# A change to a kernel

A Trainium2 kernel in Tile. Each change is traced through the code before it is run; then its result is given, and at the end why.

## The inputs

From the reference program:

~~~python
D_MODEL = 1024
BATCH = 1
SEQ = 512
DEPTH = 2
N_Q_HEADS = 8
N_KV_HEADS = 2
HEAD_DIM = 64
ATTN_WIDTH = N_Q_HEADS * HEAD_DIM
KV_WIDTH = N_KV_HEADS * HEAD_DIM
WINDOW = 128
ATTN_BLOCK = 128
GMLP_GROUPS = 4
GMLP_GROUP_DIM = 128
GMLP_WIDTH = GMLP_GROUPS * GMLP_GROUP_DIM
CHUNK = 128
SPLITS = (ATTN_WIDTH, KV_WIDTH, KV_WIDTH, ATTN_WIDTH,
          GMLP_WIDTH, GMLP_WIDTH, GMLP_WIDTH, D_MODEL, D_MODEL)
IN_WIDTH = sum(SPLITS)
ALPHA = (2 * DEPTH) ** 0.25
BETA = (8 * DEPTH) ** -0.25
LN_EPS = 1e-5
NSA_HEADS = 8
NSA_GROUPS = 2
NSA_HPG = NSA_HEADS // NSA_GROUPS
CMP_LEN = 32
CMP_STRIDE = 16
CMP_HIDDEN = 256
SEL_BLK = 64
N_SEL = 16
WINDOW_2 = 512
DSA_HEADS = 8
DSA_KV_RANK = 128
IDX_HEADS = 8
IDX_DIM = 64
DSA_TOPK = 256
DIFF_HEADS = 8
DIFF_DIM = 64
D_FF = 4 * D_MODEL
NUM_BUCKETS = 32
MAX_DISTANCE = 128
REL_HEADS = NSA_HEADS + DSA_HEADS
QBLK = 128
N_EVEN = (DEPTH + 1) // 2
N_ODD = DEPTH // 2
ALPHA_2 = (2 * DEPTH) ** 0.25
BETA_2 = (8 * DEPTH) ** -0.25
def setup_inputs(seed=0):
    out = dict(first_inputs(seed))
    for name, value in second_inputs(seed + 1).items():
        if name != "x":
            out[name + "_2"] = value
    return out
def setup_inputs(seed=0):
    import zlib
    import numpy as np
    out = dict(_drawn_inputs(seed))
    spreads = {}
    factors = {'b_in': 8.0,
     'attn_sinks': 8.0,
     'gmlp_ln_g': 8.0,
     'gmlp_ln_b': 8.0,
     'w_spatial': 2.811,
     'b_spatial': 8.0,
     'ada_b_2': 3.633,
     'nsa_pe_k_2': 8.0,
     'nsa_w1_k_2': 3.494,
     'nsa_w2_k_2': 3.588,
     'dsa_kv_norm_2': 8.0,
     'diff_subln_2': 8.0}
    for name, (base, spread) in spreads.items():
        noise = np.random.default_rng([zlib.crc32(name.encode()), seed]).standard_normal(out[name].shape)
        drawn = base * np.exp(spread * noise) if base else spread * noise
        out[name] = __import__('jax').numpy.asarray(drawn.astype(out[name].dtype))
    for name, factor in factors.items():
        out[name] = (out[name] * factor).astype(out[name].dtype)
    return out
~~~

## The kernel

This version passes the check below. Parts that the changes do not touch are left out, as marked.

~~~python
import math
from contextlib import ExitStack
from types import SimpleNamespace
import numpy as np
import concourse.bass as bass
from concourse import mybir
from concourse.masks import make_identity
F32 = mybir.dt.float32
F32R = mybir.dt.float32r
BF16 = mybir.dt.bfloat16
AF = mybir.ActivationFunctionType
ALU = mybir.AluOpType
AX = mybir.AxisListType
PSUM = bass.MemoryType.PSUM
DRAM = bass.MemoryType.DRAM
P = 128
S = 512
NT = S // P
D = 1024
KD = D // P
ALPHA = 4.0 ** 0.25
EPS = 1e-5
NEG = 1e30
def _c(a):
    return np.ascontiguousarray(a)
def fpack(w):
    k, c = w.shape
    return _c(w.reshape(k // P, P, c // P, P).transpose(2, 1, 0, 3).reshape(c // P, P, k))
def bpack(wa, wg):
    def one(w):
        return w.reshape(4, P, -1, P).transpose(2, 1, 0, 3).reshape(-1, P, 512)
    return _c(np.concatenate([one(wa), one(wg)], 2))
def tpack(w, n=512):
    k, c = w.shape
    return _c(w.reshape(k // 256, 2, P, c // n, n).transpose(3, 0, 2, 1, 4).reshape(-1, P, 2 * n))
def cols(v):
    v = v.reshape(-1, P)
    return _c(v.T)
# ... lines 39 to 48 left out
        gates = np.concatenate([np.arange(P) + P * c + b for c in range(8) for b in (2816, 3840)])
# ... lines 50 to 79 left out
    ik = w[:, 2456:2520]
# ... lines 81 to 103 left out
def bucket_table():
    n = np.arange(640) - 127
    nf = np.maximum(n, 1).astype(np.float32)
    large = 16 + (np.log(nf / np.float32(16)) / np.float32(math.log(8)) * np.float32(16)).astype(np.int32)
    b = np.where(n < 16, n, np.minimum(large, 31))
    t = np.zeros((33, 640), np.float32)
    t[:32] = (np.arange(32)[:, None] == b) & (n >= 0)
    t[32] = np.where(n < 0, NEG, 0.0)
    return t
class Ctx:
    def __init__(g, ctx, tc, A):
        nc = tc.nc
        g.tc, g.nc, g.A = tc, nc, A
        pool = lambda name, bufs, **k: ctx.enter_context(tc.tile_pool(name=name, bufs=bufs, **k))
        g.const = pool("const", 1)
        g.xp = pool("xp", 1)
        g.rawp = pool("raw", RAW)
        g.k8p = pool("k8", 12)
        g.t2p = pool("t2", 20)
        g.sm = pool("sm", 2)
        g.dr = pool("dr", 1, space=DRAM)
        g.psp = pool("ps", 8, space=PSUM)
        g.sides, g.pend = [], []
        g.plan, g.taken, g.raws, g.parts = [], 0, {}, {}
    def psum(g):
        return g.psp.tile([P, 512], F32, tag="ps", name="ps")
    def t2(g, shape=(P, 512), dtype=F32, name="t2"):
        return g.t2p.tile(list(shape), dtype, tag="t2", name=name)
    def k8(g, shape, dtype=F32, name="k8"):
        return g.k8p.tile(list(shape), dtype, tag="k8", name=name)
    def small(g, shape, name, bufs=2):
        return g.sm.tile([P] + list(shape), F32, tag=name, name=name, bufs=bufs)
    def _load(g, j):
        if j < len(g.plan) and j not in g.raws:
            ap, whole = g.plan[j]
            n = ap.shape[-1]
            r = g.rawp.tile([P, 1024], F32, tag="raw", name="raw")
            g.nc.sync.dma_start(r[:, :n], ap)
            g.raws[j] = (r, n, whole)
    def _split(g, j):
        if j < len(g.plan) and j not in g.parts:
            g._load(j)
            r, n, whole = g.raws[j]
            if whole:
                g.parts[j] = r
                return
            t = g.k8([P, 2, 1024], F32R, name="hl")
            g.nc.scalar.copy(t[:, 0, :n], r[:, :n])
            g.nc.vector.tensor_tensor(t[:, 1, :n], r[:, :n], t[:, 0, :n].bitcast(F32), op=ALU.subtract)
            g.parts[j] = t
    def take(g, ap, ahead=2):
        j = g.taken
        want = g.plan[j][0]
        assert (want.tensor.name, want.offset) == (ap.tensor.name, ap.offset), (j, want, ap)
        g.taken += 1
        for i in range(j, j + ahead + 1):
            g._split(i)
        for i in range(j, j + ahead + RAW):
            g._load(i)
        g.raws.pop(j)
        return g.parts.pop(j)
    def prefetch(g, n):
        g._split(g.taken + n)
    def spawn(g, gen, rate):
        s = [gen, rate, 0.0]
        g.sides.append(s)
        return s
    def tick(g, cost):
        for s in list(g.sides):
            s[2] = min(s[2] + cost * s[1], 4.0)
            while s[2] > 0:
                c = next(s[0], None)
                if c is None:
                    g.sides.remove(s)
                    break
                if c is BLOCKED:
                    s[2] = 0.0
                    break
                s[2] -= c
    def until(g, s, done):
        while s in g.sides and not done():
            if next(s[0], None) is None:
                g.sides.remove(s)
    def join(g, s, also=0.0):
        while s in g.sides:
            c = next(s[0], None)
            if c is None:
                g.sides.remove(s)
                break
            assert c is not BLOCKED
            if also:
                others = [o for o in g.sides if o is not s]
                keep, g.sides = g.sides, others
                g.tick(c * also)
                g.sides = [o for o in keep if o is s or o in g.sides]
RAW = 4
BLOCKED = "blocked"
MM = 0.216
class Later:
    def __init__(self):
        self.n, self.ev = 0, {}
    def at(self, delay, fn):
        self.ev.setdefault(self.n + delay, []).append((delay, fn))
    def step(self):
        c = 0.05
        todo = self.ev.pop(self.n, [])
        i = 0
        while i < len(todo):
            c += todo[i][1]() or 0.0
            todo += self.ev.pop(self.n, [])
            i += 1
        self.n += 1
        return c
    def run(self, units):
        for u in units:
            if u is BLOCKED:
                yield self.step() if self.ev else BLOCKED
                continue
            self.at(0, lambda: u(self))
            yield self.step()
        while self.ev:
            yield self.step()
def m3(g, out, ah, al, bh, bl, start, stop):
    mm = g.nc.tensor.matmul
    mm(out, ah, bh, start=start, stop=False)
    mm(out, ah, bl, start=False, stop=False)
    mm(out, al, bh, start=False, stop=stop)
def group(g, w, x, kc=KD, base=0, ps=None, cols=slice(0, S), xk=None):
    ps = g.psum() if ps is None else ps
    w4 = w[:, :, base:base + kc * P].rearrange("p a (k m) -> p a k m", k=kc)
    xk = xk or (lambda k: (x[:, 0, k], x[:, 1, k]))
    for k in range(kc):
        xh, xl = xk(k)
        m3(g, ps[:, cols], w4[:, 0, k], w4[:, 1, k], xh[:, cols], xl[:, cols], k == 0, k == kc - 1)
        if k % 2:
            g.tick(6 * MM * (cols.stop - cols.start) / S)
    return ps
def first_groups(g, aps, x, evacs):
    ws, pss = [], [g.psum() for _ in aps]
    for j, ap in enumerate(aps):
        ws.append(g.take(ap, 1))
        group(g, ws[j], x, ps=pss[j], cols=slice(0, 256))
        if g.pend:
            g.pend.pop(0)()
    while g.pend:
        g.pend.pop(0)()
    for j in range(len(aps)):
        group(g, ws[j], x, ps=pss[j], cols=slice(256, 512))
        evacs[j](pss[j])
def starting_groups(g, aps, x, evacs, feed):
    feed(0)
    ws, pss = [g.take(ap, 0) for ap in aps], [g.psum() for _ in aps]
    for k2 in range(KD // 2):
        if k2:
            feed(k2)
        for w, ps in zip(ws, pss):
            w4 = w.rearrange("p a (k m) -> p a k m", k=KD)
            for k in (2 * k2, 2 * k2 + 1):
                m3(g, ps, w4[:, 0, k], w4[:, 1, k], x[:, 0, k], x[:, 1, k], k == 0, k == KD - 1)
    for ps, ev in zip(pss, evacs):
        ev(ps)
def tout(g, w, lhs, evac, n=512, first=0, stride=None):
    nch = KD // 2
    stride = stride or nch
    for h in range(w.shape[0] // stride):
        acc = [g.psum()[:, :n] for _ in range(NT)]
        for c in range(nch):
            wt = g.take(w[h * stride + first + c])
            for t in range(NT):
                tstep(g, wt, lhs, acc[t], c, t, n)
        for t in range(NT):
            evac(t, h, acc[t])
def tstep(g, wt, lhs, acc, c, t, n=512):
    w4 = wt[:, :, :2 * n].rearrange("p a (k m) -> p a k m", k=2)
    for k in range(2):
        lh, ll = lhs(t, 2 * c + k)
        m3(g, acc, lh, ll, w4[:, 0, k], w4[:, 1, k], 2 * c + k == 0, 2 * c + k == KD - 1)
    g.tick(6 * MM * n / 512)
# ... lines 282 to 308 left out
def rstd_of(g, var, n=1, mult=None):
    nc = g.nc
    e = g.small([n], "e")
    if mult is None:
        nc.gpsimd.tensor_scalar(e, var, EPS, None, op0=ALU.add)
    else:
        nc.gpsimd.tensor_scalar(e, var, mult, EPS, op0=ALU.mult, op1=ALU.add)
    r = g.small([n], "rs")
    nc.gpsimd.tensor_tensor(r, e, g.mhalf.to_broadcast([P, n]), op=ALU.pow)
    return r
def row(g, dram):
    t = [g.t2(name="row") for _ in range(2)]
    for h in range(2):
        g.nc.sync.dma_start(t[h], dram[h * 512:(h + 1) * 512].partition_broadcast(P))
    return t
class Norm:
    def __init__(n, g, x, cols, grow, brow, out=None):
        n.g, n.x, n.cols, n.grow, n.brow, n.out = g, x, cols, grow, brow, out
        n.st, n.xn = {}, {}
        n.xT = None if out is not None else g.xp.tile([P, 2, KD, S], F32R, tag="xT", name="xT")
    def stats(n, t, h):
        if h == 0:
            n.st[t] = n.g.small([2, 6], "st", bufs=5)
        n.g.nc.vector.bn_stats(n.st[t][:, h], n.x[:, t, h * 512:(h + 1) * 512])
# ... lines 333 to 366 left out
    def residual(n):
        if n.out is not None:
            return
        g, nc = n.g, n.g.nc
        for t in range(NT):
            for h in range(2):
                s = slice(h * 512, (h + 1) * 512)
                nc.gpsimd.tensor_tensor(n.xn[t][h], n.xn[t][h], n.grow[h], op=ALU.mult)
                nc.gpsimd.tensor_tensor(n.x[:, t, s], n.xn[t][h], n.brow[h], op=ALU.add)
def ln_rows(g, gd, bd, add=None):
    nc = g.nc
    gr, br = row(g, gd), row(g, bd)
    for h in range(2):
        nc.gpsimd.tensor_scalar(gr[h], gr[h], ALPHA, None, op0=ALU.mult)
        nc.gpsimd.tensor_scalar(br[h], br[h], ALPHA, None, op0=ALU.mult)
    if add is not None:
        a = row(g, add)
        for h in range(2):
            nc.gpsimd.tensor_tensor(br[h], br[h], a[h], op=ALU.add)
    return gr, br
def ln_cols(g, dram):
    t = g.small([2, 8], "lncol")
    g.nc.sync.dma_start(t, dram)
    return t[:, 0], t[:, 1]
def mod_cols(g, gb, sh, sc):
    nc = g.nc
    t = g.small([2, 8], "modc")
    nc.vector.scalar_tensor_tensor(t[:, 0], sc, 1.0, gb[0], op0=ALU.add, op1=ALU.mult)
    nc.vector.scalar_tensor_tensor(t[:, 1], sc, 1.0, gb[1], op0=ALU.add, op1=ALU.mult)
    nc.vector.tensor_tensor(t[:, 1], t[:, 1], sh, op=ALU.add)
    return t[:, 0], t[:, 1]
def softmax(g, ps, w, bias, nm, sm, first=1e25, p=None):
    nc = g.nc
    p = g.t2(name="p")[:, :w] if p is None else p
    nc.vector.tensor_tensor_reduce(out=p, in0=ps, in1=bias, scale=1.0, scalar=first, op0=ALU.add, op1=ALU.min,
                                   accum_out=nm)
    nc.scalar.activation(p, p, AF.Exp, bias=nm, scale=-1.0, accum_out=sm)
    return p
def by_key(g, blocks, act):
    nc = g.nc
    tp = g.psum()
    for b, p in enumerate(blocks):
        nc.tensor.transpose(tp[:, b * P:(b + 1) * P], p, g.ident)
    w = len(blocks) * P
    pT = g.t2(name="pT")
    (nc.scalar.copy if act else nc.vector.tensor_copy)(pT[:, :w], tp[:, :w])
    return pT
def to_features(g, o, hi, lo, col=None):
    nc = g.nc
    ps = g.psum()
    for t in range(NT):
        nc.tensor.transpose(ps[:, t * P:(t + 1) * P], o[:, t], g.ident)
    if col is None:
        nc.scalar.copy(hi, ps)
        nc.vector.tensor_tensor(lo, ps, hi.bitcast(F32), op=ALU.subtract)
    else:
        nc.scalar.activation(hi, ps, AF.Copy, scale=col)
        nc.vector.scalar_tensor_tensor(lo, ps, col, hi.bitcast(F32), op0=ALU.mult, op1=ALU.subtract)
    return 4 * 0.06
def two_parts(g, hi, lo, src):
    g.nc.scalar.copy(hi, src)
    g.nc.vector.tensor_tensor(lo, src, hi.bitcast(F32), op=ALU.subtract)
LOOK = 3
def plan1(A, l):
    wf = A["b1_wf"][l]
    f = lambda *js: [(wf[j], False) for j in js]
    t = lambda w: [(w[j], False) for j in range(w.shape[0])]
    out = f(0, 1, 2, 4, 3, 5) + t(A["b1_wv"][l]) + f(*range(6, 18))
    for c in range(8):
        out += (f(18, 19, 20, 21) if c == 0 else f(18 + 2 * c, 19 + 2 * c) if c > 1 else []) + [(A["b1_wb"][l, c], False)]
    return out + t(A["b1_wo"][l])
def block1_layer(g, l, x, xT, rows, cols, feed=None, begin=None):
    nc, A = g.nc, g.A
    wf = A["b1_wf"][l]
    nf = wf.shape[0]
    bcol = g.small([nf], "bcol")
    nc.sync.dma_start(bcol, A["b1_bcol"][l])
    hcol = g.small([nf], "hcol")
    nc.gpsimd.tensor_scalar(hcol, bcol, 0.5, None, op0=ALU.mult)
    kT, vt = g.t2(name="kT"), g.t2(name="v")
    v = vt.rearrange("p (t c) -> p t c", t=NT)
    q = g.k8([P, 4, S], name="q")
    def ev_k(ps):
        nc.vector.tensor_scalar(kT, ps, bcol[:, 0:1], None, op0=ALU.add)
    def ev_q(c, j):
        return lambda ps: nc.vector.tensor_scalar(q[:, c], ps, bcol[:, j:j + 1], -0.125, op0=ALU.add, op1=ALU.mult)
# ... lines 453 to 459 left out
    sink = g.small([8], "sink")
    nc.sync.dma_start(sink, A["b1_sink"][l].partition_broadcast(P))
    nsink = g.small([8], "nsink")
    nc.gpsimd.tensor_scalar(nsink, sink, -1.0, None, op0=ALU.mult)
    w = g.take(wf[3]).rearrange("p a (k m) -> p a k m", k=KD)
    ps = g.psum()
    for t in range(NT):
        s = slice(t * P, (t + 1) * P)
        for k in range(KD):
            m3(g, ps[:, s], xT[:, 0, k, s], xT[:, 1, k, s], w[:, 0, k], w[:, 1, k], k == 0, k == KD - 1)
        g.tick(6 * MM)
    nc.vector.tensor_tensor(vt, ps, brow[1], op=ALU.add)
    ev_q(3, 5)(group(g, g.take(wf[5]), xT))
    vg = g.k8([P, NT, 512], name="vg")
    als = [alibi(g, 0), alibi(g, 1)]
    def ev_vg(t, h, ps):
        nc.vector.tensor_tensor(vg[:, t], ps, brow[0], op=ALU.add)
        nc.scalar.activation(vg[:, t], vg[:, t], AF.Gelu)
    tout(g, A["b1_wv"][l], by_token(xT), ev_vg)
    u = g.k8([P, 4, S], name="u")
    for c in range(4):
        ps = group(g, g.take(wf[6 + c]), xT)
        nc.scalar.activation(u[:, c], ps, AF.Gelu, bias=bcol[:, 6 + c:7 + c])
    y = {}
    attn = g.spawn(Later().run(attend1(g, q, kT, v, sink, nsink, y, als)), 0.45)
    def silu_group(dst, j):
        ps = group(g, g.take(wf[j]), xT)
        th = g.t2(name="th")
        nc.scalar.activation(th, ps, AF.Tanh, bias=hcol[:, j:j + 1], scale=0.5)
        nc.vector.tensor_scalar(dst, ps, bcol[:, j:j + 1], 0.5, op0=ALU.add, op1=ALU.mult)
        nc.vector.scalar_tensor_tensor(dst, th, 1.0, dst, op0=ALU.add, op1=ALU.mult)
    ws = g.t2((P, 4, P), name="ws")
    nc.sync.dma_start(ws, A["b1_ws"][l])
    nc.gpsimd.affine_select(out=ws, in_=ws, pattern=[[0, 4], [1, P]], compare_op=ALU.is_ge, fill=0.0,
                            base=0, channel_multiplier=-1)
    bs = g.t2((P, 4, P), name="bs")
    nc.sync.dma_start(bs.rearrange("p a b -> p (a b)"), A["b1_bs"][l].partition_broadcast(P))
    def vnorm():
        for t in range(NT):
            st = g.small([6], "vst")
            nc.vector.bn_stats(st, vg[:, t])
            mv = g.small([2], "mv")
            nc.vector.bn_aggr(mv, st)
            r = rstd_of(g, mv[:, 1:2])
            nc.vector.tensor_scalar(vg[:, t], vg[:, t], mv[:, 0:1], r, op0=ALU.subtract, op1=ALU.mult)
            nc.gpsimd.tensor_tensor(vg[:, t], vg[:, t], gln[0], op=ALU.mult)
            nc.gpsimd.tensor_tensor(vg[:, t], vg[:, t], gln[1], op=ALU.add)
            yield 1.0
    vn = g.spawn(vnorm(), 0.3)
# ... lines 509 to 513 left out
    def mix(c):
        nc.gpsimd.tensor_tensor(u[:, c], u[:, c], zg[:, c], op=ALU.mult)
        ps = g.psum()
        for t in range(NT):
            nc.tensor.matmul(ps[:, t * P:(t + 1) * P], vg[:, t, c * P:(c + 1) * P], ws[:, c], start=True, stop=True)
        m = zg[:, c].rearrange("p (t c) -> p t c", t=NT)
        nc.vector.tensor_tensor(m, ps.rearrange("p (t c) -> p t c", t=NT), bs[:, c:c + 1, :].to_broadcast([P, NT, P]), op=ALU.add)
        nc.vector.tensor_tensor(zg[:, c], zg[:, c], u[:, c], op=ALU.mult)
        two_parts(g, yg[c // 2][:, 0, c % 2], yg[c // 2][:, 1, c % 2], zg[:, c])
# ... lines 523 to 530 left out
    def attn_out(c):
        ps = g.psum()
        for t in range(NT):
            nc.tensor.transpose(ps[:, t * P:(t + 1) * P], y[c][:, t], g.ident)
        nc.vector.tensor_tensor(za[:, c], ps, za[:, c], op=ALU.mult)
        two_parts(g, ya[c // 2][:, 0, c % 2], ya[c // 2][:, 1, c % 2], za[:, c])
    def merge(c, th, w):
        if c % 2 == 0:
            mg.append(g.k8([P, 2, 2, S], F32R, name="mg"))
        for b, yy in enumerate((ya, yg)):
            ps = group(g, w, None, 4, 512 * b, xk=lambda k: (yy[k // 2][:, 0, k % 2], yy[k // 2][:, 1, k % 2]))
            nc.vector.scalar_tensor_tensor(th[b], th[b], 1.0, ps, op0=ALU.add, op1=ALU.mult)
        nc.gpsimd.tensor_tensor(th[0], th[0], th[1], op=ALU.add)
        hi, lo = mg[c // 2][:, 0, c % 2], mg[c // 2][:, 1, c % 2]
        nc.scalar.activation(hi, th[0], AF.Copy, scale=0.5)
        nc.vector.scalar_tensor_tensor(lo, th[0], 0.5, hi.bitcast(F32), op0=ALU.mult, op1=ALU.subtract)
    def gate(c, b):
        j = 18 + 2 * c + b
        ps = group(g, g.take(wf[j]), xT)
        s = g.t2(name="th")
        nc.scalar.activation(s, ps, AF.Tanh, bias=hcol[:, j:j + 1], scale=0.5)
        return s
# ... lines 553 to 566 left out
    def ev(t, h, ps):
        nc.vector.tensor_tensor(x[:, t, h * 512:(h + 1) * 512], x[:, t, h * 512:(h + 1) * 512], ps, op=ALU.add)
        norm.stats(t, h)
    tout_norm(g, A["b1_wo"][l], by_token4(mg), ev, norm)
    return norm.xT
def alibi(g, c):
    nc = g.nc
    al = g.t2((P, 2, 2 * P), name="al")
    for a in range(2):
        nc.sync.dma_start(al[:, a], g.A["c_alibi"])
        nc.gpsimd.tensor_scalar(al[:, a], al[:, a], 2.0 ** -(c + 4 * a + 1), None, op0=ALU.mult)
    return al
def attend1(g, q, kT, v, sink, nsink, y, als):
    nc = g.nc
    for c in range(4):
        if c < 2:
            als.append(alibi(g, c + 2))
        st = SimpleNamespace(nm=g.small([NT, 2], "nm"), sums=g.small([NT, 2], "sums"), pv=g.psum())
        for t in range(NT):
            yield lambda pl: unit1(g, pl, c, t, q, kT, v, sink, nsink, y, als[c], st)
def unit1(g, pl, c, t, q, kT, v, sink, nsink, y, al, st):
    nc = g.nc
    nb = 2 if t else 1
# ... lines 590 to 600 left out
    def s2():
        pT = by_key(g, [p[:, a, b * P:(b + 1) * P] for a in range(2) for b in range(nb)], t % 2)
        pl.at(1, lambda: s3(pT))
        return 2 * nb * 0.06
# ... lines 605 to 624 left out
def start(g):
    nc, A = g.nc, g.A
    g.ident = g.const.tile([P, P], F32, name="ident")
    make_identity(nc, g.ident)
    g.identb = g.const.tile([P, P], BF16, name="identb")
    nc.gpsimd.tensor_copy(g.identb, g.ident)
    g.mhalf = g.const.tile([P, 1], F32, name="mhalf")
    nc.gpsimd.memset(g.mhalf, -0.5)
    xT = g.xp.tile([P, 2, KD, S], F32R, tag="xT", name="xT")
# ... lines 634 to 639 left out
    def feed(k):
        k2 = slice(2 * k, 2 * k + 2)
        nc.scalar.copy(xT[:, 0, k2], raw[k])
        nc.vector.tensor_tensor(xT[:, 1, k2], raw[k], xT[:, 0, k2].bitcast(F32), op=ALU.subtract)
    return xT, feed
def residual0(g, x):
    nc, A = g.nc, g.A
    for t in range(NT):
        nc.sync.dma_start(x[:, t], A["x"][:, t])
    b = row(g, A["b1_rows"][0, 0])
    for t in range(NT):
        for h in range(2):
            s = slice(h * 512, (h + 1) * 512)
            nc.gpsimd.tensor_scalar(x[:, t, s], x[:, t, s], ALPHA, None, op0=ALU.mult)
            nc.gpsimd.tensor_tensor(x[:, t, s], x[:, t, s], b[h], op=ALU.add)
def ada_start(g):
    nc, A = g.nc, g.A
    c = g.const.tile([P, 8], F32, name="cact")
    nc.sync.dma_start(c, A["c_col"])
    th = g.const.tile([P, 8], F32, name="cth")
    nc.scalar.activation(th, c, AF.Tanh, scale=0.5)
    nc.vector.tensor_scalar(th, th, 1.0, 0.5, op0=ALU.add, op1=ALU.mult)
    nc.vector.tensor_tensor(c, c, th, op=ALU.mult)
    g.cact = c
    g.ones = g.const.tile([P, 1], F32, name="ones")
    nc.gpsimd.memset(g.ones, 1.0)
    g.adab = g.const.tile([P, 2, 48], F32, name="adab")
    nc.sync.dma_start(g.adab, A["ada_bcol"])
    g.adac = g.const.tile([P, 2, 4, 8], F32, name="adac")
    g.grow = {(l, i): g.dr.tile([1, D], F32, name=f"grow{l}{i}") for l in range(2) for i in range(2)}
def ada(g, l):
    nc, A = g.nc, g.A
    def load(n):
        j, k = divmod(n, KD)
        r = g.t2(name="adar")
        nc.sync.dma_start(r, A["ada_w"][l, k * P:(k + 1) * P, j * 512:(j + 1) * 512])
        return r
    rs = [load(0), load(1)]
    for j in range(12):
# ... lines 679 to 693 left out
        ps = g.psum()
# ... lines 695 to 704 left out
        yield 1.0
def modulations(g, done):
    yield from bias_vectors(g)
    yield from ada(g, 0)
    done.add(True)
    yield from ada(g, 1)
def bias_vectors(g):
    nc, A = g.nc, g.A
    w = g.const.tile([33, 16], F32, name="rb")
    nc.gpsimd.memset(w[32:33], 1.0)
    nc.sync.dma_start(w[0:32], A["rel_bias"])
    g.bvec = g.dr.tile([16, 640], F32, name="bvec")
# ... lines 717 to 730 left out
def bias_tile(g, h):
    t = g.t2(name="bt")
    src = bass.AP(tensor=g.bvec.tensor, offset=g.bvec.offset + h * 640, ap=[[1, P], [1, 512]])
    g.nc.sync.dma_start(t, src)
    return t
def bias_cols(t, first, n, step=1):
    c = t[:, 511 - first:512 - first]
    return bass.AP(tensor=c.tensor, offset=c.offset, ap=[list(c.ap[0]), [-step, n]])
def plan_even(A):
    f = lambda *js: [(A["ev_wf"][j], False) for j in js]
    t = lambda w, whole=False: [(w[j], whole) for j in range(w.shape[0])]
    return (f(0, 1, 2, 3) + t(A["ev_wt"]) + t(A["nsa_w1k"], True) + t(A["nsa_w1v"], True) + f(4, 5, 6, 10, 7, 11, 8, 12, 9, 13, 14, 15, 16)
            + t(A["ev_wo"]))
def by_token4(parts):
    return lambda t, k: tuple(parts[k // 2][:, i, k % 2, t * P:(t + 1) * P] for i in range(2))
def by_token(xT):
    return lambda t, k: (xT[:, 0, k, t * P:(t + 1) * P], xT[:, 1, k, t * P:(t + 1) * P])
def even_mixer(g, xT):
    nc, A = g.nc, g.A
    wf = A["ev_wf"]
    vv = g.k8([P, 4, 512], name="vv")
    ks, kw = vv[:, 0], vv[:, 1]
    vs, vw = vv[:, 2].rearrange("p (t c) -> p t c", t=NT), vv[:, 3].rearrange("p (t c) -> p t c", t=NT)
    blocks = {}
    def ev_c(s):
        def ev(ps):
            blocks[s] = blocks_of(g, ps, s)
        return ev
# ... lines 759 to 761 left out
    gates = g.small([NT, 8, 3], "gates", 1)
    iw = g.small([NT, 8], "iw", 1)
    ss = g.small([NT], "ss")
    def ev(t, h, ps):
        nc.vector.tensor_copy(vs[:, t], ps[:, 0:128])
        nc.scalar.copy(vw[:, t], ps[:, 128:256])
        nc.vector.tensor_copy(ckv[:, t], ps[:, 256:384])
        junk = g.t2(name="junk")
        nc.scalar.activation(junk[:, :P], ps[:, 256:384], AF.Square, accum_out=ss[:, t:t + 1])
        nc.scalar.activation(gates[:, t].rearrange("p h b -> p (h b)"), ps[:, 384:408], AF.Tanh, scale=0.5)
        nc.vector.tensor_scalar(iw[:, t], ps[:, 408:416], 8 ** -0.5 * 64 ** -0.5, None, op0=ALU.mult)
    tout(g, A["ev_wt"], by_token(xT), ev, n=416)
    nc.vector.tensor_scalar(gates, gates, 1.0, 0.5, op0=ALU.add, op1=ALU.mult)
    rs = rstd_of(g, ss, NT, 1.0 / 128)
    kvn = g.t2((P, P), name="kvn")
    nc.sync.dma_start(kvn, A["kv_norm"].partition_broadcast(P))
    for t in range(NT):
        nc.vector.scalar_tensor_tensor(ckv[:, t], ckv[:, t], rs[:, t:t + 1], kvn, op0=ALU.mult, op1=ALU.mult)
    kc, vc = g.small([32], "kc", 1), g.small([P], "vc", 1)
    w2k, w2v = g.t2((P, 2, P), name="w2k"), g.t2((P, 2, 64), name="w2v")
    nc.sync.dma_start(w2k, A["nsa_w2k"])
    nc.sync.dma_start(w2v, A["nsa_w2v"])
    hk = compress(g, blocks["k"], "k")
    hv = compress(g, blocks["v"], "v")
    q = {}
    def q_group(c, j):
        q[c] = g.t2(name="q")
        nc.scalar.mul(q[c], group(g, g.take(wf[j]), xT), -0.125)
    q_group(0, 4)
    ps = g.psum()
    for b in range(2):
        nc.tensor.matmul(ps[:, 0:62], w2k[:, b], hk[:, b], start=b == 0, stop=b == 1)
    nc.vector.tensor_copy(kc[0:64, 0:31], ps[0:64, 0:31])
    nc.scalar.copy(kc[64:128, 0:31], ps[64:128, 31:62])
    ps = g.psum()
    for a in range(2):
        for b in range(2):
            nc.tensor.matmul(ps[0:31, a * 64:a * 64 + 64], hv[:, b, a * 31:a * 31 + 31], w2v[:, b], start=b == 0, stop=b == 1)
    nc.vector.tensor_copy(vc[0:31], ps[0:31, 0:128])
    oT = []
    nsa = g.spawn(Later().run(nsa_units(g, q, ks, kw, vs, vw, kc, vc, gates, oT)), 0.7)
    ik = g.t2(name="ik")
    nc.scalar.copy(ik, group(g, g.take(wf[5]), xT))
    isc = {t: g.t2(name="isc") for t in range(1, NT)}
    idx = [(c, a, t) for c in range(4) for a in range(2) for t in range(1, NT)]
    pend = []
    def idx_unit(iq, c, a, t):
        w = (t + 1) * P
        r = slice(64 * a, 64 * a + 64)
        ps = g.psum()
        nc.tensor.matmul(ps[:, :w], iq[r, t * P:(t + 1) * P], ik[r, :w], start=True, stop=True)
        rel = g.t2(name="rel")
        nc.scalar.activation(rel[:, :w], ps[:, :w], AF.Relu)
        h = 2 * c + a
        if h == 0:
            nc.vector.tensor_scalar(isc[t][:, :w], rel[:, :w], iw[:, t, 0:1], None, op0=ALU.mult)
        else:
            nc.vector.scalar_tensor_tensor(isc[t][:, :w], rel[:, :w], iw[:, t, h:h + 1], isc[t][:, :w],
                                           op0=ALU.mult, op1=ALU.add)
        g.tick(w * 4 / 2400)
    for c in range(4):
        iq = g.t2(name="iq")
        nc.vector.tensor_copy(iq, group(g, g.take(wf[6 + c]), xT))
        for a in range(2):
            for t in range(1, NT):
                idx_unit(iq, c, a, t)
        if c < 3:
            q_group(c + 1, 10 + c)
    for t in range(1, NT):
        nc.gpsimd.affine_select(out=isc[t][:, t * P:(t + 1) * P], in_=isc[t][:, t * P:(t + 1) * P], pattern=[[-1, P]],
                                compare_op=ALU.is_ge, fill=-1e30, base=0, channel_multiplier=1)
    masks = {}
    topk = g.spawn(top_k(g, isc, masks), 1.0)
    wuk, wuv = g.t2(name="wuk"), g.t2(name="wuv")
    nc.sync.dma_start(wuk, A["dsa_wuk"])
    nc.sync.dma_start(wuv, A["dsa_wuv"])
    dq = {}
    def dq_group(c):
        dq[c] = g.t2(name="dq")
        nc.scalar.mul(dq[c], group(g, g.take(wf[13 + c]), xT), -0.125)
    ckT = g.t2(name="ckT")
    ps = g.psum()
    for t in range(NT):
        nc.tensor.transpose(ps[:, t * P:(t + 1) * P], ckv[:, t], g.ident)
    nc.vector.tensor_copy(ckT, ps)
    dq_group(0)
    dk = g.k8([P, 4, S], name="dk")
    for c in range(4):
        ps = g.psum()
        nc.tensor.matmul(ps, wuk[:, c * P:(c + 1) * P], ckT, start=True, stop=True)
        nc.scalar.copy(dk[:, c], ps)
        g.tick(0.85)
    dv = g.k8([P, NT, 512], name="dv")
    for t in range(NT):
        ps = g.psum()
        nc.tensor.matmul(ps, ckT[:, t * P:(t + 1) * P], wuv, start=True, stop=True)
        nc.vector.tensor_copy(dv[:, t], ps)
        g.tick(0.85)
    for c in range(1, 4):
        dq_group(c)
    g.join(nsa, also=1.0)
    g.join(topk)
    dsa = g.spawn(Later().run(dsa_units(g, dq, dk, dv, masks, oT)), 1.0)
    g.join(dsa)
    return oT
def blocks_of(g, ps, s):
    nc = g.nc
    qt = g.k8([P, 2, 16, 64], name="qt")[:, 0]
    for par in range(2):
        for a in range(2):
            src = ps[a * 64:a * 64 + 64, par:par + 1]
            src = bass.AP(tensor=src.tensor, offset=src.offset, ap=[list(src.ap[0]), [2, 16], [16, 31]])
            dst = qt[par * 64:par * 64 + 64, :, a * 31:a * 31 + 31]
            if par:
                nc.scalar.copy(dst, src)
            else:
                nc.vector.tensor_copy(dst, src)
    pe = g.small([16], "pe")
    nc.sync.dma_start(pe, g.A["nsa_pe" + s])
    nc.vector.tensor_copy(qt[:, :, 62], pe)
    return qt
def compress(g, qt, s):
    nc, A = g.nc, g.A
    hid = [g.psum(), g.psum()]
    for c in range(4):
        w1 = g.take(A["nsa_w1" + s][c]).rearrange("p (a b) -> p a b", a=4)
        for j in range(4):
            for b in range(2):
                nc.tensor.matmul(hid[b][:, :63], w1[:, j, b * P:(b + 1) * P], qt[:, 4 * c + j, :63],
                                 start=c + j == 0, stop=c == 3 and j == 3)
    out = g.small([2, 62], "cmp" + s, 1)
    pb = g.small([2], "peb")
    for b in range(2):
        nc.vector.tensor_copy(pb[:, b:b + 1], hid[b][:, 62:63])
        nc.scalar.activation(out[:, b], hid[b][:, :62], AF.Gelu_apprx_tanh, bias=pb[:, b:b + 1])
    return out
def top_k(g, isc, masks):
    nc = g.nc
    for t in range(1, NT):
        w = (t + 1) * P
        acc = isc[t]
        for _ in range(16):
            m8 = g.small([8], "m8")
            nc.vector.max(m8, acc[:, :w])
            nc.vector.match_replace(out=acc[:, :w], in_to_replace=m8, in_values=acc[:, :w], imm_value=-3e38)
            yield 1.2
        masks[t] = g.t2((P, 512), BF16, name="tm")
        nc.vector.tensor_scalar(masks[t][:, :w], acc[:, :w], -2e38, 2.0 ** 100, op0=ALU.is_gt, op1=ALU.mult)
        yield 0.3
def new_part(g, oT):
    oT.append(g.k8([P, 2, 2, S], F32R, name="oT"))
def nsa_units(g, q, ks, kw, vs, vw, kc, vc, gates, oT):
    nc = g.nc
    bts = [[bias_tile(g, 0), bias_tile(g, 4)]]
    for c in range(4):
        while c not in q:
            yield BLOCKED
        if c < 3:
            bts.append([bias_tile(g, c + 1), bias_tile(g, c + 5)])
        if c % 2 == 0:
            new_part(g, oT)
        st = SimpleNamespace(sums=g.small([3, NT, 2], "sums6"), nm=g.small([3, NT, 2], "nm6"), o=g.t2((P, NT, P), name="o"),
                             bt=bts[c], q=q[c], part=(oT[c // 2][:, 0, c % 2], oT[c // 2][:, 1, c % 2]))
        st.gates = gates.rearrange("p t (a c) b -> p b t a c", a=2)[:, :, :, :, c]
        for b in range(3):
            st.pv = pv = g.psum()
            for a in range(2):
                if b == 0:
                    yield lambda pl: cmp_unit(g, pl, st, pv, a, kc, vc)
                else:
                    for t in range(NT):
                        yield lambda pl: nsa_unit(g, pl, st, pv, a, b, t, *((ks, vs) if b == 1 else (kw, vw)))
def nsa_branch(g, pl, st, pv, b):
    nc = g.nc
    s = st.sums[:, b]
    nc.vector.tensor_scalar(s, s, 1e-30, None, op0=ALU.max)
    nc.vector.reciprocal(s, s)
    nc.vector.tensor_tensor(s, s, st.gates[:, b], op=ALU.mult)
    o = st.o if b == 0 else g.t2((P, NT, P), name="ob")
    nc.vector.tensor_tensor(o.rearrange("p t (a d) -> p t a d", a=2), pv.rearrange("p (t a d) -> p t a d", t=NT, a=2),
                            s.unsqueeze(3).to_broadcast([P, NT, 2, 64]), op=ALU.mult)
    if b:
        (nc.gpsimd if b == 1 else nc.vector).tensor_tensor(st.o, st.o, o, op=ALU.add)
    if b == 2:
        pl.at(2, lambda: to_features(g, st.o, *st.part))
def cmp_unit(g, pl, st, pv, a, kc, vc):
    nc = g.nc
    r = slice(64 * a, 64 * a + 64)
    ps = g.psum()
# ... lines 951 to 958 left out
    def s2():
        tp = g.psum()
        pT = g.t2(name="pT")
        for t in range(NT):
            n = 8 * t + 7
            nc.tensor.transpose(tp[:n, t * P:(t + 1) * P], p[:, t, :n], g.ident)
        for t in range(NT):
            n = 8 * t + 7
            nc.vector.tensor_copy(pT[:n, t * P:(t + 1) * P], tp[:n, t * P:(t + 1) * P])
        pl.at(1, lambda: s3(pT))
        return 4 * 0.06
    def s3(pT):
        for t in range(NT):
            n = 8 * t + 7
            nc.tensor.matmul(pv[:, (2 * t + a) * 64:(2 * t + a + 1) * 64], pT[:n, t * P:(t + 1) * P],
                             vc[:n, a * 64:a * 64 + 64], start=True, stop=True)
        if a == 1:
            nsa_branch(g, pl, st, pv, 0)
        return 4 * 0.11
    pl.at(LOOK, s2)
    return 4 * 0.1
def nsa_unit(g, pl, st, pv, a, b, t, k, v):
    nc = g.nc
    r = slice(64 * a, 64 * a + 64)
    w = (t + 1) * P
    ps = g.psum()
    nc.tensor.matmul(ps[:, :w], st.q[r, t * P:(t + 1) * P], k[r, :w], start=True, stop=True)
    p = softmax(g, ps[:, :w], w, bias_cols(st.bt[a], 512 - w, w), st.nm[:, b, t, a:a + 1], st.sums[:, b, t, a:a + 1])
    def s2():
        pT = by_key(g, [p[:, n * P:(n + 1) * P] for n in range(t + 1)], b == 1)
        pl.at(1, lambda: s3(pT))
        return (t + 1) * 0.06
    def s3(pT):
        for n in range(t + 1):
            nc.tensor.matmul(pv[:, (2 * t + a) * 64:(2 * t + a + 1) * 64], pT[:, n * P:(n + 1) * P],
                             v[:, n, a * 64:a * 64 + 64], start=n == 0, stop=n == t)
        if a == 1 and t == NT - 1:
            nsa_branch(g, pl, st, pv, b)
        return (t + 1) * 0.11
    pl.at(LOOK, s2)
    return w * 4 / 2400
def dsa_units(g, q, k, v, masks, oT):
    nc = g.nc
    bts = [[bias_tile(g, 8), bias_tile(g, 9)]]
    for c in range(4):
        if c < 3:
            bts.append([bias_tile(g, 8 + 2 * (c + 1) + a) for a in range(2)])
        if c % 2 == 0:
            new_part(g, oT)
        st = SimpleNamespace(sums=g.small([NT, 2], "sums"), nm=g.small([NT, 2], "nm"), pv=g.psum(), bt=bts[c], q=q[c],
                             k=k[:, c], part=(oT[2 + c // 2][:, 0, c % 2], oT[2 + c // 2][:, 1, c % 2]))
        for a in range(2):
            for t in range(NT):
                yield lambda pl: dsa_unit(g, pl, st, c, a, t, v, masks)
def dsa_unit(g, pl, st, c, a, t, v, masks):
    nc = g.nc
    r = slice(64 * a, 64 * a + 64)
    w = (t + 1) * P
    h = 2 * c + a
    ps = g.psum()
    nc.tensor.matmul(ps[:, :w], st.q[r, t * P:(t + 1) * P], st.k[r, :w], start=True, stop=t == 0)
    if t:
        nc.tensor.matmul(ps[:, :w], g.identb, masks[t][:, :w], start=False, stop=True)
    p = softmax(g, ps[:, :w], w, bias_cols(st.bt[a], 512 - w, w), st.nm[:, t, a:a + 1], st.sums[:, t, a:a + 1])
    def s2():
        pT = by_key(g, [p[:, n * P:(n + 1) * P] for n in range(t + 1)], t % 2)
        pl.at(1, lambda: s3(pT))
        return (t + 1) * 0.06
    def s3(pT):
# ... lines 1028 to 1042 left out
LAMBDA_INIT = 0.8 - 0.6 * math.exp(-0.3 * 1)
def plan_odd(A):
    f = lambda *js: [(A["od_wf"][j], False) for j in js]
    t = lambda w: [(w[j], False) for j in range(w.shape[0])]
    return f(0, 1, 2, 3) + t(A["od_wv"]) + f(*range(4, 16)) + t(A["od_wo"])
def odd_mixer(g, xT):
    nc, A = g.nc, g.A
    wf = A["od_wf"]
# ... lines 1051 to 1057 left out
    nlam = g.small([1], "nlam", 1)
    nc.vector.tensor_tensor(nlam, ls[:, 1:2], ls[:, 0:1], op=ALU.subtract)
    nc.vector.tensor_scalar(nlam, nlam, -LAMBDA_INIT, None, op0=ALU.add)
    sub = g.small([1], "sub", 1)
    nc.sync.dma_start(sub, A["diff_subln"])
    nc.vector.tensor_scalar(sub, sub, 1.0 - LAMBDA_INIT, None, op0=ALU.mult)
    q, k = {}, {}
    def ev_q(h):
        def ev(ps):
            q[h] = g.t2(name="q")
            nc.scalar.mul(q[h], ps, -0.125)
        return ev
    def ev_k(h):
        def ev(ps):
            k[h] = g.t2(name="k")
            nc.vector.tensor_copy(k[h], ps)
        return ev
    first_groups(g, [wf[j] for j in range(4)], xT, [ev_q(0), ev_k(0), ev_q(1), ev_k(1)])
    v = [g.k8([P, NT, 512], name="v") for _ in range(2)]
    def ev(t, h, ps):
        (nc.scalar.copy if t % 2 else nc.vector.tensor_copy)(v[h][:, t], ps)
    tout(g, A["od_wv"], by_token(xT), ev)
    oT = []
    diff = g.spawn(Later().run(diff_units(g, q, k, v, nlam, sub, oT)), 0.85)
    for j in range(4, 16):
        (ev_k if j % 2 else ev_q)(j // 2)(group(g, g.take(wf[j]), xT))
    g.join(diff)
    return oT
def diff_units(g, q, k, v, nlam, sub, oT):
    bts = [[bias_tile(g, 0), bias_tile(g, 1)]]
    for h in range(8):
        while h not in k:
            yield BLOCKED
        if h < 7:
            bts.append([bias_tile(g, 2 * h + 2 + m) for m in range(2)])
        if h % 2 == 0:
            new_part(g, oT)
        st = SimpleNamespace(sums=g.small([NT, 2], "sums"), nm=g.small([NT, 2], "nm"), ss=g.small([NT], "ss"), pv=g.psum(),
                             bt=bts[h], q=q[h], k=k[h], part=(oT[h // 2][:, 0, h % 2], oT[h // 2][:, 1, h % 2]))
        for t in range(NT):
            yield lambda pl: diff_unit(g, pl, st, h, t, v[h // 4], nlam, sub)
def diff_unit(g, pl, st, h, t, v, nlam, sub):
    nc = g.nc
    w = (t + 1) * P
    p = []
    for m in range(2):
        r = slice(64 * m, 64 * m + 64)
        ps = g.psum()
        nc.tensor.matmul(ps[:, :w], st.q[r, t * P:(t + 1) * P], st.k[r, :w], start=True, stop=True)
        p.append(softmax(g, ps[:, :w], w, bias_cols(st.bt[m], 512 - w, w), st.nm[:, t, m:m + 1], st.sums[:, t, m:m + 1]))
    def s1():
        s = st.sums[:, t]
        nc.vector.reciprocal(s, s)
        nc.vector.tensor_tensor(s[:, 1:2], s[:, 1:2], nlam, op=ALU.mult)
        nc.scalar.activation(p[1], p[1], AF.Copy, scale=s[:, 1:2])
        nc.vector.scalar_tensor_tensor(p[0], p[0], s[:, 0:1], p[1], op0=ALU.mult, op1=ALU.add)
    def s2():
        pT = by_key(g, [p[0][:, n * P:(n + 1) * P] for n in range(t + 1)], True)
        pl.at(1, lambda: s3(pT))
        return (t + 1) * 0.06
# ... lines 1118 to 1131 left out
    return 2 * w * 4 / 2400
def mixer_out(g, wname, oT, x, l, cols, rows):
    nc = g.nc
    g1 = row(g, g.grow[l, 0][0])
    norm = Norm(g, x, cols, *rows)
    def ev(t, h, ps):
        s = slice(h * 512, (h + 1) * 512)
        tmp = g.t2(name="tmp")
        nc.vector.tensor_tensor(tmp, ps, g1[h], op=ALU.mult)
        nc.vector.tensor_tensor(x[:, t, s], x[:, t, s], tmp, op=ALU.add)
        norm.stats(t, h)
    tout_norm(g, g.A[wname], by_token4(oT), ev, norm)
    return norm.xT
def plan_mlp(A, l):
    out = []
    for qr in range(4):
        out += [(A["mlp_w1"][l, 8 * qr + f], False) for f in range(8)]
        out += [(A["mlp_w2"][l, 16 * h + 4 * qr + c], False) for h in range(2) for c in range(4)]
    return out
def mlp(g, l, x, xT, cols, rows, out=None):
# ... lines 1152 to 1154 left out
    for qr in range(4):
        hid = []
        def ev_h(f):
            def ev(ps):
                if f % 2 == 0:
                    hid.append(g.k8([P, 2, 2, S], F32R, name="hid"))
                r = g.t2(name="r")
                nc.scalar.activation(r, ps, AF.Relu)
                nc.vector.tensor_tensor(r, r, r, op=ALU.mult)
                two_parts(g, hid[f // 2][:, 0, f % 2], hid[f // 2][:, 1, f % 2], r)
            return ev
# ... lines 1166 to 1172 left out
        def ev(t, h, ps):
            s = slice(h * 512, (h + 1) * 512)
            tmp = g.t2(name="tmp")
            nc.vector.tensor_tensor(tmp, ps, g2[h], op=ALU.mult)
            (nc.vector if norm else nc.gpsimd).tensor_tensor(x[:, t, s], x[:, t, s], tmp, op=ALU.add)
            if norm:
                norm.stats(t, h)
        if norm:
            tout_norm(g, w2, by_token4(hid), ev, norm, first=qr * 4, stride=16)
        else:
            tout(g, w2, by_token4(hid), ev, first=qr * 4, stride=16)
    return norm.xT
def program(tc, A, out):
    with ExitStack() as ctx:
        g = Ctx(ctx, tc, A)
        ctx.enter_context(tc.manual_schedule())
        g.plan = plan1(A, 0) + plan1(A, 1) + plan_even(A) + plan_mlp(A, 0) + plan_odd(A) + plan_mlp(A, 1)
        xT, feed = start(g)
        x = g.xp.tile([P, NT, D], F32, tag="x", name="x")
        done, mod = set(), []
        def begin():
            residual0(g, x)
            ada_start(g)
            mod.append(g.spawn(modulations(g, done), 0.4))
        def cols0():
            return ln_cols(g, A["b1_lncol"][0])
        def rows0():
            return ln_rows(g, A["b1_rows"][0, 1], A["b1_rows"][0, 2], A["b1_rows"][1, 0])
        xT = block1_layer(g, 0, x, xT, rows0, cols0, feed, begin)
        def cols1():
            g.until(mod[0], lambda: done)
            return mod_cols(g, ln_cols(g, A["b1_lncol"][1]), g.adac[:, 0, 0], g.adac[:, 0, 1])
        xT = block1_layer(g, 1, x, xT, lambda: ln_rows(g, A["b1_rows"][1, 1], A["b1_rows"][1, 2]), cols1)
        b2 = A["b2_rows"]
        for l in range(2):
            oT = (even_mixer if l == 0 else odd_mixer)(g, xT)
            cols = mod_cols(g, ln_cols(g, A["b2_lncol"][l, 0]), g.adac[:, l, 2], g.adac[:, l, 3])
            xT = mixer_out(g, "ev_wo" if l == 0 else "od_wo", oT, x, l, cols, ln_rows(g, b2[l, 0, 0], b2[l, 0, 1]))
            if l == 0:
                def cols3():
                    g.join(mod[0])
                    return mod_cols(g, ln_cols(g, A["b2_lncol"][0, 1]), g.adac[:, 1, 0], g.adac[:, 1, 1])
                xT = mlp(g, l, x, xT, cols3, lambda: ln_rows(g, b2[l, 1, 0], b2[l, 1, 1]))
            else:
                mlp(g, l, x, xT, lambda: None, lambda: (row(g, b2[l, 1, 0]), row(g, b2[l, 1, 1])), out=out)
def kernel(**inputs):
    import concourse.bacc as bacc
    import concourse.tile as tile
    from concourse.bass_utils import run_bass_kernel_spmd
    arrays = layout({n: np.asarray(a) for n, a in inputs.items()})
    nc = bacc.Bacc("TRN2", target_bir_lowering=False, num_devices=1)
    A = {n: nc.dram_tensor(f"in_{n}", a.shape, F32, kind="ExternalInput").ap() for n, a in arrays.items()}
    out = nc.dram_tensor("out", (S, D), F32, kind="ExternalOutput").ap()
    with tile.TileContext(nc) as tc:
        program(tc, A, out)
    r = run_bass_kernel_spmd(nc, [{f"in_{n}": a for n, a in arrays.items()}], core_ids=[0])
    return np.asarray(r.results[0]["out"]).reshape(1, S, D)
~~~

## The check

Each version is built for the chip and then run in the instruction-level simulator with its race detector on. The run must end, and the outputs must be finite and agree with the reference within bounds. A version can fail by a data race, a semaphore race, a deadlock, NaN or inf, wrong values, a read of memory that it has not written, or a refusal by the build. The simulator fills memory that was never written with NaN and refuses most reads of bytes that still belong to an earlier tile. Tile gives a tile its slot at its first write; tiles of one tag take their slots in the order in which the code first writes them, while other ready work may be reordered; a deadlock over slots is found when the kernel is built.

## Change 1, to the kernel above

~~~diff
--- before.py
+++ after.py
@@ -427,6 +427,7 @@
     g.nc.scalar.copy(hi, src)
     g.nc.vector.tensor_tensor(lo, src, hi.bitcast(F32), op=ALU.subtract)
 LOOK = 3
+R_ATTN, R_NSA, R_IDX, R_TOPK, R_DIFF, R_MOD = 0.45, 0.3, 0.6, 1.0, 0.85, 0.4
 def plan1(A, l):
     wf = A["b1_wf"][l]
     f = lambda *js: [(wf[j], False) for j in js]
@@ -481,7 +482,7 @@
         ps = group(g, g.take(wf[6 + c]), xT)
         nc.scalar.activation(u[:, c], ps, AF.Gelu, bias=bcol[:, 6 + c:7 + c])
     y = {}
-    attn = g.spawn(Later().run(attend1(g, q, kT, v, sink, nsink, y, als)), 0.45)
+    attn = g.spawn(Later().run(attend1(g, q, kT, v, sink, nsink, y, als)), R_ATTN)
     def silu_group(dst, j):
         ps = group(g, g.take(wf[j]), xT)
         th = g.t2(name="th")
@@ -783,10 +784,10 @@
     nc.sync.dma_start(w2v, A["nsa_w2v"])
     hk = compress(g, blocks["k"], "k")
     hv = compress(g, blocks["v"], "v")
-    q = {}
+    q, iq, dq = Parts(g, "q"), Parts(g, "iq"), Parts(g, "dq")
     def q_group(c, j):
-        q[c] = g.t2(name="q")
-        nc.scalar.mul(q[c], group(g, g.take(wf[j]), xT), -0.125)
+        ps = group(g, g.take(wf[j]), xT)
+        nc.scalar.mul(q.new(c), ps, -0.125)
     q_group(0, 4)
     ps = g.psum()
     for b in range(2):
@@ -798,47 +799,26 @@
         for b in range(2):
             nc.tensor.matmul(ps[0:31, a * 64:a * 64 + 64], hv[:, b, a * 31:a * 31 + 31], w2v[:, b], start=b == 0, stop=b == 1)
     nc.vector.tensor_copy(vc[0:31], ps[0:31, 0:128])
-    oT = []
-    nsa = g.spawn(Later().run(nsa_units(g, q, ks, kw, vs, vw, kc, vc, gates, oT)), 0.7)
+    oT = {}
+    nsa = g.spawn(Later().run(nsa_units(g, q, ks, kw, vs, vw, kc, vc, gates, oT)), R_NSA)
     ik = g.t2(name="ik")
     nc.scalar.copy(ik, group(g, g.take(wf[5]), xT))
     isc = {t: g.t2(name="isc") for t in range(1, NT)}
-    idx = [(c, a, t) for c in range(4) for a in range(2) for t in range(1, NT)]
-    pend = []
-    def idx_unit(iq, c, a, t):
-        w = (t + 1) * P
-        r = slice(64 * a, 64 * a + 64)
-        ps = g.psum()
-        nc.tensor.matmul(ps[:, :w], iq[r, t * P:(t + 1) * P], ik[r, :w], start=True, stop=True)
-        rel = g.t2(name="rel")
-        nc.scalar.activation(rel[:, :w], ps[:, :w], AF.Relu)
-        h = 2 * c + a
-        if h == 0:
-            nc.vector.tensor_scalar(isc[t][:, :w], rel[:, :w], iw[:, t, 0:1], None, op0=ALU.mult)
-        else:
-            nc.vector.scalar_tensor_tensor(isc[t][:, :w], rel[:, :w], iw[:, t, h:h + 1], isc[t][:, :w],
-                                           op0=ALU.mult, op1=ALU.add)
-        g.tick(w * 4 / 2400)
+    idx = g.spawn(Later().run(idx_units(g, iq, ik, iw, isc)), R_IDX)
     for c in range(4):
-        iq = g.t2(name="iq")
-        nc.vector.tensor_copy(iq, group(g, g.take(wf[6 + c]), xT))
-        for a in range(2):
-            for t in range(1, NT):
-                idx_unit(iq, c, a, t)
+        ps = group(g, g.take(wf[6 + c]), xT)
+        nc.vector.tensor_copy(iq.new(c), ps)
         if c < 3:
             q_group(c + 1, 10 + c)
-    for t in range(1, NT):
-        nc.gpsimd.affine_select(out=isc[t][:, t * P:(t + 1) * P], in_=isc[t][:, t * P:(t + 1) * P], pattern=[[-1, P]],
-                                compare_op=ALU.is_ge, fill=-1e30, base=0, channel_multiplier=1)
+    g.join(idx, also=1.0)
     masks = {}
-    topk = g.spawn(top_k(g, isc, masks), 1.0)
+    topk = g.spawn(top_k(g, isc, masks), R_TOPK)
     wuk, wuv = g.t2(name="wuk"), g.t2(name="wuv")
     nc.sync.dma_start(wuk, A["dsa_wuk"])
     nc.sync.dma_start(wuv, A["dsa_wuv"])
-    dq = {}
     def dq_group(c):
-        dq[c] = g.t2(name="dq")
-        nc.scalar.mul(dq[c], group(g, g.take(wf[13 + c]), xT), -0.125)
+        ps = group(g, g.take(wf[13 + c]), xT)
+        nc.scalar.mul(dq.new(c), ps, -0.125)
     ckT = g.t2(name="ckT")
     ps = g.psum()
     for t in range(NT):
@@ -859,11 +839,49 @@
         g.tick(0.85)
     for c in range(1, 4):
         dq_group(c)
+    g.join(topk, also=1.0)
+    dsa = g.spawn(Later().run(dsa_units(g, dq, dk, dv, masks, oT)), 1.0)
     g.join(nsa, also=1.0)
-    g.join(topk)
-    dsa = g.spawn(Later().run(dsa_units(g, dq, dk, dv, masks, oT)), 1.0)
     g.join(dsa)
-    return oT
+    return [oT[k] for k in sorted(oT)]
+class Parts:
+    def __init__(n, g, name):
+        n.g, n.name, n.made = g, name, []
+    def new(n, c):
+        if not n.made:
+            n.tile = n.g.k8([P, 4, S], name=n.name)
+        n.made.append(c)
+        return n.tile[:, c]
+    def __contains__(n, c):
+        return c in n.made
+    def __getitem__(n, c):
+        return n.tile[:, c]
+def idx_units(g, iq, ik, iw, isc):
+    for c in range(4):
+        while c not in iq:
+            yield BLOCKED
+        for a in range(2):
+            for t in range(1, NT):
+                yield lambda pl: idx_unit(g, pl, iq[c], 2 * c + a, t, ik, iw, isc[t])
+def idx_unit(g, pl, iq, h, t, ik, iw, isc):
+    nc = g.nc
+    w = (t + 1) * P
+    r = slice(64 * (h % 2), 64 * (h % 2) + 64)
+    ps = g.psum()
+    nc.tensor.matmul(ps[:, :w], iq[r, t * P:(t + 1) * P], ik[r, :w], start=True, stop=True)
+    def s1():
+        rel = g.t2(name="rel")
+        nc.scalar.activation(rel[:, :w], ps[:, :w], AF.Relu)
+        if h == 0:
+            nc.vector.tensor_scalar(isc[:, :w], rel[:, :w], iw[:, t, 0:1], None, op0=ALU.mult)
+        else:
+            nc.vector.scalar_tensor_tensor(isc[:, :w], rel[:, :w], iw[:, t, h:h + 1], isc[:, :w], op0=ALU.mult, op1=ALU.add)
+        if h == 7:
+            s = isc[:, t * P:w]
+            nc.gpsimd.affine_select(out=s, in_=s, pattern=[[-1, P]], compare_op=ALU.is_ge, fill=-1e30, base=0,
+                                    channel_multiplier=1)
+    pl.at(0, s1)
+    return w * 4 / 2400
 def blocks_of(g, ps, s):
     nc = g.nc
     qt = g.k8([P, 2, 16, 64], name="qt")[:, 0]
@@ -908,8 +926,8 @@
         masks[t] = g.t2((P, 512), BF16, name="tm")
         nc.vector.tensor_scalar(masks[t][:, :w], acc[:, :w], -2e38, 2.0 ** 100, op0=ALU.is_gt, op1=ALU.mult)
         yield 0.3
-def new_part(g, oT):
-    oT.append(g.k8([P, 2, 2, S], F32R, name="oT"))
+def new_part(g, oT, i):
+    oT[i] = g.k8([P, 2, 2, S], F32R, name="oT")
 def nsa_units(g, q, ks, kw, vs, vw, kc, vc, gates, oT):
     nc = g.nc
     bts = [[bias_tile(g, 0), bias_tile(g, 4)]]
@@ -919,7 +937,7 @@
         if c < 3:
             bts.append([bias_tile(g, c + 1), bias_tile(g, c + 5)])
         if c % 2 == 0:
-            new_part(g, oT)
+            new_part(g, oT, c // 2)
         st = SimpleNamespace(sums=g.small([3, NT, 2], "sums6"), nm=g.small([3, NT, 2], "nm6"), o=g.t2((P, NT, P), name="o"),
                              bt=bts[c], q=q[c], part=(oT[c // 2][:, 0, c % 2], oT[c // 2][:, 1, c % 2]))
         st.gates = gates.rearrange("p t (a c) b -> p b t a c", a=2)[:, :, :, :, c]
@@ -1004,7 +1022,7 @@
         if c < 3:
             bts.append([bias_tile(g, 8 + 2 * (c + 1) + a) for a in range(2)])
         if c % 2 == 0:
-            new_part(g, oT)
+            new_part(g, oT, 2 + c // 2)
         st = SimpleNamespace(sums=g.small([NT, 2], "sums"), nm=g.small([NT, 2], "nm"), pv=g.psum(), bt=bts[c], q=q[c],
                              k=k[:, c], part=(oT[2 + c // 2][:, 0, c % 2], oT[2 + c // 2][:, 1, c % 2]))
         for a in range(2):
@@ -1077,12 +1095,12 @@
     def ev(t, h, ps):
         (nc.scalar.copy if t % 2 else nc.vector.tensor_copy)(v[h][:, t], ps)
     tout(g, A["od_wv"], by_token(xT), ev)
-    oT = []
-    diff = g.spawn(Later().run(diff_units(g, q, k, v, nlam, sub, oT)), 0.85)
+    oT = {}
+    diff = g.spawn(Later().run(diff_units(g, q, k, v, nlam, sub, oT)), R_DIFF)
     for j in range(4, 16):
         (ev_k if j % 2 else ev_q)(j // 2)(group(g, g.take(wf[j]), xT))
     g.join(diff)
-    return oT
+    return [oT[k] for k in sorted(oT)]
 def diff_units(g, q, k, v, nlam, sub, oT):
     bts = [[bias_tile(g, 0), bias_tile(g, 1)]]
     for h in range(8):
@@ -1091,7 +1109,7 @@
         if h < 7:
             bts.append([bias_tile(g, 2 * h + 2 + m) for m in range(2)])
         if h % 2 == 0:
-            new_part(g, oT)
+            new_part(g, oT, h // 2)
         st = SimpleNamespace(sums=g.small([NT, 2], "sums"), nm=g.small([NT, 2], "nm"), ss=g.small([NT], "ss"), pv=g.psum(),
                              bt=bts[h], q=q[h], k=k[h], part=(oT[h // 2][:, 0, h % 2], oT[h // 2][:, 1, h % 2]))
         for t in range(NT):
@@ -1193,7 +1211,7 @@
         def begin():
             residual0(g, x)
             ada_start(g)
-            mod.append(g.spawn(modulations(g, done), 0.4))
+            mod.append(g.spawn(modulations(g, done), R_MOD))
         def cols0():
             return ln_cols(g, A["b1_lncol"][0])
         def rows0():
~~~

### Trace

1. The hunks, in order.
- Rate constants are added. `R_ATTN`, `R_TOPK`, `R_DIFF` and `R_MOD` keep their old values. `R_NSA` goes from 0.7 to 0.3, and `R_IDX` is new at 0.6.
- `q`, `iq` and `dq` become `Parts`: one k8 tile [P,4,512] each, in place of up to four t2 tiles each.
- The index units move to a side generator. Their mask moves into the `h == 7` case.
- `topk` is joined before `nsa`, and `dsa` is spawned while `nsa` may still run.
- `oT` becomes a dict with explicit indices, in the odd mixer too.
- `modulations` takes `R_MOD`.

2. Weight order. The plan has wf 4, 5, 6, 10, 7, 11, 8, 12, 9, 13, 14, 15, 16. The code takes 4 (`q_group(0, 4)`), 5 (ik), 6, then 10, 7, 11, 8, 12 and 9 from the loop, then 13 to 16 from `dq_group`. The side generators call no `take`. The assert in `take` holds.

3. Does a consumer index a part before it exists? `Parts.new(0)` makes the tile and appends c. `q.new(c)` is evaluated as an argument, and `nc.scalar.mul` is emitted directly after it. No `tick` lies between, so no side runs between the append and the write. The group finishes first, in `ps = group(...)`. For c=0, `nsa_units` finds 0 in q; for c=1 it yields BLOCKED until `q_group(1, 10)`. `dsa_units` starts after all four dq columns are written. Each column is written whole, [P,512], before its reader is emitted.

4. Could `join` meet BLOCKED? `g.join(idx, also=1.0)` follows `iq.new(3)` and `q_group(3, 12)`, so `while c not in iq` is false for every c. `nsa` is only ticked there, where BLOCKED is tolerated, and it has all its q. The same holds at `g.join(nsa, also=1.0)`. The `assert c is not BLOCKED` holds.

5. Late binding. `yield lambda pl: idx_unit(g, pl, iq[c], 2 * c + a, t, ...)` is called by `self.at(0, lambda: u(self))` and `self.step()` before the generator resumes, so c, a and t are current. `pl.at(0, s1)` appends to `ev[n]` after it was popped, and `todo += self.ev.pop(self.n, [])` picks it up in the same step. First trip: h=0, t=1, w=256, and `tensor_scalar` writes isc[1][:, :256]. Middle trip: h=3 takes partitions 64:128 and accumulates. Last trip: h=7, t=3, w=512, then columns 384:512 are masked. The order of additions over h is unchanged.

6. Is the mask legal and ordered? `affine_select` runs on gpsimd over isc, which is SBUF. The vector write to isc precedes it in code, and `top_k` is spawned only after `join(idx)`. Tile tracks those accesses. The pattern and fill are those of the removed loop, so the values are the same. `rel` reads its PSUM tile on scalar, which is legal.

7. The order of parts. `nsa` creates keys 0 and 1, `dsa` keys 2 and 3. With both running, dict insertion may be 0, 2, 1, 3, but `[oT[k] for k in sorted(oT)]` restores 0..3. `part` indexes `oT[2 + c // 2]` after `new_part(g, oT, 2 + c // 2)`. In the odd mixer the keys are 0..3 from h // 2. A plain append would have mixed these up; the explicit index closes it.

8. k8 slots, 12. The overlap of nsa and dsa holds vv, q, dq, dk, dv and up to four oT, which is 9. The last `take` with ahead=2 leaves two split weights, total 11. While `dq_group(3)` runs: vv, q, dq, dk, dv, oT[0], possibly oT[1], and three weights, 10. iq ends at `join(idx)`. During idx: vv, q, iq, oT[0] and three weights, 7. Whether the omitted ckv lines use k8 cannot be seen; ckv ends with the ckT transposes in any case. The count fits.

9. How far is nsa when dsa starts? A 512-column group ticks 4 × 1.296 = 5.18. Up to `join(idx)`, eight groups plus about 4 units of idx give 45 × 0.3 ≈ 14. The dq, dk and dv work gives 27.5 × 0.3 ≈ 8. The rest of topk, 58.5 − 27.5 = 31, gives about 9. The nsa total is near 73, about 18 per c, so nsa is in c=1 when dsa starts. The overlap is long and both pipes want t2.

10. t2 slots, 20. In `Later`, step i+3 runs s2(i), s3(i-1), then u(i+3). At first sight s2 holds three p and two pT.

11. Correction to step 10: in `by_key` all transposes of p(i) precede the copy into pT(i), so p(i)'s slot can serve it. A pipe then holds four at once. nsa adds bias tiles 4 (2 at c=3) and o 1, giving 9. dsa has bias tiles 4 and the same four, 8, or 9 if its omitted output tile is live. The masks add 3. Together that is 20, or 21 for short stretches, plus whatever `ada` has prefetched if it is still alive. Its length is omitted.

12. Does 21 or a little more close a cycle? A waiting p is written by vector. The oldest p of either pipe needs only PE transposes into a PSUM tile, and they do not read the waiting p. PE is a separate queue, so that slot can come free. Bias tiles are written by sync DMA and their reader is only the next c. PSUM has 8 slots: two pv, the score tiles and tp, about 5 or 6. The removal of q, iq and dq from t2 frees up to eight there. The margin is thin, but no closed cycle follows from the printed lines.

13. Small tags. `sums6` and `nm6` belong to nsa, `sums` and `nm` to dsa. Each has 2 buffers and each is used by one pipe in this phase, so the overlap adds no sharing. `m8` is used only by top_k.

14. PSUM reads and writes. The nsa and dsa pv tiles are distinct live tiles, so they lie in different banks. dsa's second matmul with `start=False` directly follows its `start=True` in the same callback, so no nsa matmul lands between them in that bank.

15. Weighing. Values, indices and ordering close. The riskiest new access is the p tile of `softmax` when nsa and dsa overlap on t2. It is closed by the transposes in `by_key` that release the oldest p on another queue, less firmly if `ada` still holds tiles. The forecast is a pass, with a slot deadlock as the main alternative.

Verdict before the run: it passes the check (chance of passing: 64 in 100).

### Result

The version passed the check.

## Why change 1 passed

A near version read memory that it had not written, or went out of bounds:

~~~text
RuntimeError: Attempt to read data for sbuf tensor iq_6716 (id: 860) accessed memory that's potentially conflicting with
  - hl_6277 (line 133, 
~~~

From that version to this one:

~~~diff
--- before.py
+++ after.py
@@ -787,5 +787,6 @@
     q, iq, dq = Parts(g, "q"), Parts(g, "iq"), Parts(g, "dq")
     def q_group(c, j):
-        nc.scalar.mul(q.new(c), group(g, g.take(wf[j]), xT), -0.125)
+        ps = group(g, g.take(wf[j]), xT)
+        nc.scalar.mul(q.new(c), ps, -0.125)
     q_group(0, 4)
     ps = g.psum()
@@ -806,5 +807,6 @@
     idx = g.spawn(Later().run(idx_units(g, iq, ik, iw, isc)), R_IDX)
     for c in range(4):
-        nc.vector.tensor_copy(iq.new(c), group(g, g.take(wf[6 + c]), xT))
+        ps = group(g, g.take(wf[6 + c]), xT)
+        nc.vector.tensor_copy(iq.new(c), ps)
         if c < 3:
             q_group(c + 1, 10 + c)
@@ -816,5 +818,6 @@
     nc.sync.dma_start(wuv, A["dsa_wuv"])
     def dq_group(c):
-        nc.scalar.mul(dq.new(c), group(g, g.take(wf[13 + c]), xT), -0.125)
+        ps = group(g, g.take(wf[13 + c]), xT)
+        nc.scalar.mul(dq.new(c), ps, -0.125)
     ckT = g.t2(name="ckT")
     ps = g.psum()
~~~

The easiest place to break is the publication of a part. `new` does `n.made.append(c)`, and `idx_units` waits only on `while c not in iq`. `group` calls `g.tick`, which advances the spawned `idx` generator. So the column must not be published until the group has been emitted. `ps = group(g, g.take(wf[6 + c]), xT)` followed by `nc.vector.tensor_copy(iq.new(c), ps)` does that: no tick stands between the append and the write.

The near version wrote `tensor_copy(iq.new(c), group(...))`. Python evaluates `iq.new(c)` first. The ticks inside `group` then found c in `made`, and `idx_unit` emitted its matmul on `iq[r, ...]` before the copy in program order. Tile orders accesses as they are written, so no dependency repaired it.

The message names a read of `iq_6716` against `hl_6277`. `hl` is the split weight tile, of the same tag `k8`, so the bytes still belonged to it. Which column c was read is not shown.

The deciding rule, that the first write must precede the read in emitted order, comes from the code and the message. The old kernel was protected because `idx_unit` was called inline after the copy into `iq`.

On a chip. No chip run of this version is shown, and a pass in the simulator leaves that open.

The trace in hindsight. Step 3 decided it: it named the argument order, `group` finishing first, and the absence of a tick before the write. That is what the near run tests. Recounts hold: 8 groups at 5.18 plus about 4 give about 45; top-k costs 58.5; the k8 peak of the overlap is 11 of 12. The nsa total comes to about 74.5 with the 0.05 per step, beside "near 73", and c=1 still stands. Steps 11 and 12 leave a thin margin on t2, resting partly on left-out `ada`, `cmp_unit` and `dsa_unit` lines; step 8 leaves `ckv` open. The pass settles that neither slot count deadlocks in the build. Step 15 ranks the t2 overlap as riskiest, although the near run broke at the access closed in step 3.

To carry over. When inline work becomes a generator advanced by ticks, check that a part's readiness mark is set after every call that can tick and directly before the emitted write, or after that write, with Python's argument order included.
